# A change to a kernel

A Trainium2 kernel in raw Bass. Each change is traced through the code before it is run; then its result is given, and at the end why.

## The inputs

From the reference program:

~~~python
D_MODEL = 1024
BATCH = 1
SEQ = 256
DEPTH = 2
N_META = 16
N_HEADS = 16
N_KV_HEADS = 4
HEAD_DIM = 64
GROUP = N_HEADS // N_KV_HEADS
WINDOW = 128
BLOCK = 128
ATTN_SCALE = 1.0 / math.sqrt(HEAD_DIM)
Q_DIM = N_HEADS * HEAD_DIM
KV_DIM = N_KV_HEADS * HEAD_DIM
QKV_DIM = Q_DIM + 2 * KV_DIM
NEG_INF = -1e30
NUM_BUCKETS = 32
MAX_EXACT = NUM_BUCKETS // 2
MAX_DISTANCE = 128
RWKV_HEAD = 64
RWKV_HEADS = D_MODEL // RWKV_HEAD
D_DECAY_LORA = 64
D_AAA_LORA = 64
D_GATE_LORA = 160
GN_EPS = 64e-5
D_FF = int(round(8 * D_MODEL / 3 / 256)) * 256
N_EXPERTS = 8
TOP_K = 2
D_FF_EXPERT = 7 * D_MODEL // 2
ALPHA = (2 * DEPTH) ** 0.25
BETA = (8 * DEPTH) ** -0.25
LN_EPS = 1e-5
N_ATTN = (DEPTH + 1) // 2
N_RWKV = DEPTH // 2
kernel_name = "hybrid_swa_sink_rwkv7_moe_deepnorm"
~~~

The reference program's inputs, by name, type and shape:

~~~text
x: float32 [1, 256, 1024]
meta_tokens: float32 [16, 1024]
rel_bias: float32 [32, 16]
ln_mix_g: float32 [2, 1024]
ln_mix_b: float32 [2, 1024]
ln_ffn_g: float32 [2, 1024]
ln_ffn_b: float32 [2, 1024]
attn_w_qkv: float32 [1, 1024, 1536]
attn_b_qkv: float32 [1, 1536]
attn_sinks: float32 [1, 16]
attn_w_o: float32 [1, 1024, 1024]
rwkv_mu: float32 [1, 6, 1024]
rwkv_w0: float32 [1, 1024]
rwkv_w1: float32 [1, 1024, 64]
rwkv_w2: float32 [1, 64, 1024]
rwkv_a0: float32 [1, 1024]
rwkv_a1: float32 [1, 1024, 64]
rwkv_a2: float32 [1, 64, 1024]
rwkv_g1: float32 [1, 1024, 160]
rwkv_g2: float32 [1, 160, 1024]
rwkv_k_k: float32 [1, 1024]
rwkv_k_a: float32 [1, 1024]
rwkv_r_k: float32 [1, 16, 64]
rwkv_w_rkv: float32 [1, 3, 1024, 1024]
rwkv_lnx_g: float32 [1, 1024]
rwkv_lnx_b: float32 [1, 1024]
rwkv_w_o: float32 [1, 1024, 1024]
ffn_w_gu: float32 [1, 1024, 5632]
ffn_w_down: float32 [1, 2816, 1024]
moe_router: float32 [1, 1024, 8]
moe_w_gu: float32 [1, 8, 1024, 7168]
moe_w_down: float32 [1, 8, 3584, 1024]
~~~

## The kernel

This version passes the check below. Parts that the changes do not touch are left out, as marked.

~~~python
from contextlib import ExitStack
import numpy as np
import concourse.bass as bass
from concourse import mybir
from concourse.alu_op_type import AluOpType as ALU
F32, I32 = mybir.dt.float32, mybir.dt.int32
F32R = mybir.dt.float32r
ACT = mybir.ActivationFunctionType
AX = mybir.AxisListType
P = 128
D = 1024
KC = D // P
N_META, SEQ = 16, 256
# ... lines 14 to 16 left out
D_FF, D_FFE, EXPERTS = 2816, 3584, 8
# ... lines 18 to 106 left out
OUT_PIECE = D // QUADS
# ... lines 108 to 110 left out
BIG_EXPERT = BIG_GU + D_FFE * D // P // BIG
# ... lines 112 to 115 left out
CAP = 96
TOKENS = T - N_META
TT = TOKENS // P
PASSES = -(-TOKENS // CAP)
HALF = EXPERTS // 2 * CAP
JOBS = 2 * KC
X_BANK = [4, 5, 0, 1, 2, 3, 6, 7]
RT_LOGITS, RT_SEL, RT_EXP, RT_POS, RT_FLAG, RT_GATES = 1, 8, 10, 11, 13, 19
GN_NORMED, GN_SUM, GN_ROOT = 9, 17, 18
def gn_scaled(k):
    return GN_ROOT + (1 if k == 0 else 2 * k)
def gn_out(k):
    return GN_ROOT + (2 * k + 3 if k < KC - 1 else 2 * KC)
# ... lines 129 to 134 stand in the diff
BIG_SLOTS_AT, BIG_PUT, BIG_SCATTER = 0, 1, 1
BLK = 32
BLOCKS = CAP // BLK
MASKS = ["low2", "low2T", "upper_eq", "upper"] + [f"off{b}" for b in LEVELS] + ["eye64"]
def build(nc, A, OUT):
    ctx = ExitStack()
    with ctx:
        def sb(name, shape, dtype=F32):
            return ctx.enter_context(nc.sbuf_tensor(name, shape, dtype))
        def sem(name):
            return ctx.enter_context(nc.semaphore(name))
        ring = sb("ring", [P, SLOTS, TILES * P])
        h = sb("h", [P, KC, T])
        with nc.sbuf_tensor("z", [P, KC, T], F32) as z, nc.sbuf_tensor("sq", [P, KC, T], F32) as sq:
            pass
        z_r, sq_r = sb("z_rounded", [P, KC, T], F32R), sb("sq_rounded", [P, KC, T], F32R)
        rstd = sb("rstd", [P, T])
        eye = sb("eye", [P, P])
        ones_d = sb("ones_d", [P, P])
        same_head = sb("same_head", [P, P])
        mean_head = sb("mean_head", [P, P])
        vec = sb("vec", [P, N_VEC])
        wc = sb("wc", [P, KC, N_CH])
        flag = ctx.enter_context(nc.sbuf_tensor("flag", [P, 1], I32))
        with nc.sbuf_tensor("arena", [P, ARENA], F32) as arena, nc.sbuf_tensor("spare", [P, SPARE], F32) as spare:
            pass
        def rounded(name, start, shape):
            with ExitStack() as place:
                if start:
                    place.enter_context(nc.sbuf_tensor(f"before_{name}", [P, start], F32R))
# ... lines 165 to 170 stand in the diff
            v = memory[:, start:start + n]
            if len(shape) == 1:
                return v
# ... lines 174 to 186 left out
        def v_all(name, n=T):
            return vec[:, VCOL[name]:VCOL[name] + KC].unsqueeze(2).broadcast_to([P, KC, n])
# ... lines 189 to 254 left out
        x_all = sb("x_all", [P, KC, EXPERTS * CAP])
        hid_T = sb("hid_T", [P, GROUPS, BLOCKS, PIECE])
        hn_hi = sb("hn_hi", [P, TT, D], F32R)
        hn_lo = sb("hn_lo", [P, TT, D], F32R)
        ROWS_AT = KC * EXPERTS * CAP + GROUPS * BLOCKS * PIECE
        WORK_AT = ROWS_AT + 2 * TT * D
        experts = sb("experts", [P, ARENA - WORK_AT - 4 * TILES * P])
        w_hi = sb("w_hi", [P, 2, TILES * P], F32R)
        w_lo = sb("w_lo", [P, 2, TILES * P], F32R)
        put = sb("put", [P, EXPERTS, TOKENS], F32R)
        gates_hl = sb("gates_split", [P, TT, 2, EXPERTS], F32R)
        ones = sb("ones", [P, P])
        taken = [0]
        def next_of(*shape):
            taken[0] += int(np.prod(shape))
            return carve(taken[0] - int(np.prod(shape)), *shape, memory=experts)
        hid = next_of(BLOCKS, PIECE)
        y_rows = next_of(D)
        logits_T = y_rows[0:EXPERTS, 0:TOKENS]
        router = next_of(KC, EXPERTS)
        lg = next_of(TT, EXPERTS)
        cmp_a = next_of(TT, EXPERTS, EXPERTS)
        cmp_b = next_of(TT, EXPERTS, EXPERTS)
        before = next_of(EXPERTS, EXPERTS)
        sel = next_of(TT, EXPERTS)
        ex = next_of(TT, EXPERTS)
        top = next_of(TT)
        gates = next_of(TT, EXPERTS)
# ... lines 283 to 288 stand in the diff
        BIG_AT = ARENA - IN_ARENA * BIG
        assert WORK_AT + taken[0] <= BIG_AT and IN_ROWS * BIG <= 2 * TT * D
# ... lines 291 to 297 left out
        pick = sq_flat[:, 0:TT * EXPERTS * CAP].rearrange("p (t e c) -> p t e c", t=TT, e=EXPERTS)
        z_rows = z[:, :, :].rearrange("p k t -> p (k t)")[:, 0:TT * D].rearrange("p (t d) -> p t d", t=TT)
        gb = h[:, :, :].rearrange("p k t -> p (k t)")[:, 0:2 * D].rearrange("p (i d) -> p i d", i=2)
        stats, mean_var = rstd[:, 0:24].rearrange("p (t c) -> p t c", t=TT), rstd[:, 24:28].rearrange("p (t c) -> p t c", t=TT)
        off_mean, warm = rstd[:, 28:30], rstd[:, 30:31]
# ... lines 303 to 308 stand in the diff
        first_part, first_hi = [sem(f"first_slab_part{i}") for i in range(3)], sem("first_slab_quarters_rounded")
        part_hi, part_lo = sem("slab_quarters_rounded"), sem("slab_quarters_split")
# ... lines 311 to 340 left out
        scattered = sem("expert_out_scattered")
        zsum = [sem(f"residual{i}_added") for i in range(4)]
        z_front = [sem(f"residual{i}_six_tiles_summed") for i in range(3)]
# ... lines 344 to 352 left out
        pads = sem("pads_cleared")
# ... lines 354 to 358 left out
        rt_pe, rt_dve, rt_act = sem("router_products"), sem("router_vector_steps"), sem("router_scalar_steps")
        picked = sem("picks_built")
        yn_rounded, yn_split = sem("expert_out_rounded"), sem("expert_out_split")
        last_out = sem("blocks_of_last_expert_out_in_psum")
        y_moved_a, y_moved_v = sem("out_rows_moved_by_scalar"), sem("out_rows_moved_by_vector")
        slots_ps, slots_kept = sem("slot_gates_in_psum"), sem("slot_gates_kept")
        put_ps, put_kept = sem("puts_in_psum"), sem("puts_kept")
# ... lines 366 to 371 stand in the diff
            return ((6, 7, 5)[b], 0) if last else (6 + b // 2, OUT_PIECE * (b % 2))
        def moved(j, b, last=False):
            bank, at = out_at(b, last)
            return (y_rows[BLK * b:BLK * (b + 1), OUT_PIECE * j:OUT_PIECE * (j + 1)],
# ... lines 376 to 378 left out
        def _(sp):
# ... lines 380 to 391 left out
            def more_slabs(first, last, used):
                whole = -(-first // SLOTS), last // SLOTS
                for n in range(first, SLOTS * whole[0]):
                    sp.wait_ge(used, n - SLOTS + 1)
                    sp.dma_start(ring[:, n % SLOTS, :], A["slabs"][n, :, :]).then_inc(loaded[n % SLOTS], 16)
                with sp.Fori(*whole) as i:
                    for j in range(SLOTS):
                        sp.wait_ge(used, SLOTS * i + (j - SLOTS + 1))
                        sp.dma_start(ring[:, j:j + 1, :],
                                     A["slabs"][bass.ds(SLOTS * i + j, 1), :, :].rearrange("s p c -> p s c"))\
# ... lines 402 to 406 left out
            def load_big(j, n):
                sp.dma_start(big[j].unsqueeze(1), A["moe"][bass.ds(n, 1), :, :].rearrange("s p c -> p s c"))\
# ... lines 409 to 422 left out
            sp.wait_ge(rt_dve, RT_FLAG)
# ... lines 424 to 434 left out
            sp.dma_start(gb[:, :, :], A["last_norm"].unsqueeze(0).broadcast_to([P, 2, D])).then_inc(s_last_norm, 16)
            for c in range(4):
                t, at = last_part(c)
                sp.wait_ge(last_out_set, c + 1)
                sp.dma_start(OUT[:, t, at], z_rows[:, t, at]).then_inc(s_out, 16)
            sp.wait_ge(s_out, 16 * 4)
        @block.gpsimd
        def _(pool):
            pool.dma_start(bv[0:1, :], A["b_v"]).then_inc(s_bv, 16)
            pool.dma_start(sinks[:, :], A["sinks"].broadcast_to([P, HEADS])).then_inc(s_sinks, 16)
# ... lines 445 to 460 left out
            for tile, row, source, first, n in V_ROWS:
                rows = v_tail if source == 4 else vn[:, source, :]
                pool.dma_start(vn[row:row + n, tile, :], rows[first:first + n, :]).then_inc(s_vrows, 16)
# ... lines 464 to 483 left out
            def sum_front(l):
                cols = columns_of(l)
                pool.wait_ge(zsum[l], 2)
                pool.tensor_tensor(out=sq[:, KC - 1, cols], in0=z[:, 0, cols], in1=z[:, 1, cols], op=ALU.add)\
                    .then_inc(z_front[l], 1)
                for m in range(2, FRONT):
                    pool.wait_ge(zsum[l], m + 1)
                    pool.wait_ge(z_front[l], m - 1)
                    pool.tensor_tensor(out=sq[:, KC - 1, cols], in0=sq[:, KC - 1, cols], in1=z[:, m, cols], op=ALU.add)\
                        .then_inc(z_front[l], 1)
# ... lines 494 to 503 left out
            for part, c, *level in order:
                n, q = tokens_of(c), c % 2
                def mask(name):
                    i = MASKS.index(name)
                    return masks[:, i:i + 1, 0:n].broadcast_to([P, KC // 2, n])
                if part == "first":
                    for g in range(2):
                        at = (slice(None), slice(4 * g, 4 * g + 4), slice(0, n))
                        pool.wait_ge(c_dve, DV["b_ra", c, 0, g])
                        pool.tensor_tensor(out=ttm[q][at], in0=ltm[q][at], in1=mask("low2T"), op=ALU.mult)\
                            .then_inc(c_pool, 1)
                    for g in range(2):
                        at = (slice(None), slice(4 * g, 4 * g + 4), slice(0, n))
                        pool.wait_ge(c_pool, PV["ttm0", c, 0, g])
                        pool.tensor_tensor(out=ttm[q][at], in0=ttm[q][at], in1=mask("eye64"), op=ALU.add)\
                            .then_inc(c_pool, 1)
                elif part == "level":
                    for g in range(2):
# ... lines 522 to 524 left out
                        pool.tensor_tensor(out=otm[len(levels_done) % 2][at], in0=ltm[q][at],
                                           in1=mask(f"off{LEVELS[level[0]]}"), op=ALU.mult).then_inc(c_pool, 1)
                    levels_done.append((c, level[0]))
                elif part == "x" and c:
                    at = (slice(None), slice(None), slice(START[c], START[c] + n))
                    pool.tensor_tensor(out=z[at], in0=r_[at], in1=k_[at], op=ALU.mult).then_inc(rk_steps, 1)
                    pool.wait_ge(rk_steps, c)
                    pool.tensor_tensor(out=z[at], in0=z[at], in1=v_all("r_k", n), op=ALU.mult).then_inc(rk_set, 1)
            for m in range(KC):
                pool.wait_ge(gn_dve, GN_NORMED + m)
                pool.tensor_tensor(out=gated_y[:, m, TEXT], in0=r_[:, m, TEXT], in1=g_[:, m, TEXT], op=ALU.mult)\
                    .then_inc(gn_pool, 1)
            sum_front(2)
            pool.wait_ge(slab_used, SL_O2 + 1)
            pool.dma_start(router[:, :, :], A["router"]).then_inc(s_router, 16)
# ... lines 540 to 545 stand in the diff
                def mm(out, w, x, start, stop):
                    return pe.matmul(out, x, w, start=start, stop=stop) if tokens_stay else \
                        pe.matmul(out, w, x, start=start, stop=stop)
# ... lines 549 to 580 left out
            def layer_norm(l):
                cols = columns_of(l)
                n = (cols.stop - cols.start) // 4
                if l < 3:
                    pe.wait_ge(z_front[l], FRONT - 1)
                    mm = pe.matmul(PS[:, 0, cols], ones_d[:, :], sq[:, KC - 1, cols], start=True, stop=False)
                    if l == 0:
                        mm.then_inc(gu_free, 2)
                    for k in range(FRONT, KC):
                        pe.wait_ge(zsum[l], k + 1)
# ... lines 591 to 980 left out
            pe.wait_ge(rt_dve, RT_LOGITS)
# ... lines 982 to 988 left out
            pe.wait_ge(rt_dve, RT_SEL)
            for t in range(TT):
                for i in range(t + 1):
                    mm = pe.matmul(PS[:, 7, EXPERTS * t:EXPERTS * (t + 1)], ones[:, :] if i < t else tri[:, :],
                                   sel[:, i, :], start=i == 0, stop=i == t)
            mm.then_inc(rt_pe, 1)
            for t in range(TT):
                mm = pe.matmul(PS[0:1, 6, 32:32 + EXPERTS], ones[:, 0:1], sel[:, t, :], start=t == 0, stop=t == TT - 1)
            mm.then_inc(rt_pe, 1)
            keep_clock(14, 5)
            def gather(o):
                def rows_of(j, rows, first):
                    half, k = divmod(j, KC)
                    for t in range(TT):
                        mm = pe.matmul(PS[:, X_BANK[j % 8], 0:HALF], rows[:, t, P * k:P * k + P],
                                       pick[:, t, 4 * half:4 * half + 4, :].rearrange("p e c -> p (e c)"),
                                       start=first and t == 0, stop=not first and t == TT - 1)
# ... lines 1006 to 1013 left out
                for j in range(2, JOBS):
# ... lines 1015 to 1018 left out
                    if j == 6:
                        pe.wait_ge(rt_dve, RT_FLAG)
                    if j >= 8:
# ... lines 1022 to 1043 stand in the diff
                    to = put[0:CAP, e, P * t:P * (t + 1)]
# ... lines 1045 to 1052 stand in the diff
                            mm = pe.matmul(out(j, b), x(b), piece, start=first(b), stop=last, skip_group_check=True)
                    return mm
                def quad(j):
                    return slice(BLK * j, BLK * (j + 1))
# ... lines 1057 to 1066 stand in the diff
                        pe.wait_ge(rows_set, GROUPS * q + 1)
                    for c in range(2):
                        k = 2 * (i % PH) + c
                        mm = pieces(lambda j, b: PS[quad(j), bank + b, 0:PIECE],
                                    lambda b: x_all[:, k, CAP * e + BLK * b:CAP * e + BLK * (b + 1)],
                                    [(j, w[:, PIECE * (QUADS * c + j):PIECE * (QUADS * c + j + 1)]) for j in range(QUADS)],
                                    lambda b: k == 0, k == KC - 1)
# ... lines 1074 to 1080 stand in the diff
                        tiles.setdefault(t, []).append((j, w[:, OUT_PIECE * x:OUT_PIECE * (x + 1)]))
                    for t, parts in tiles.items():
                        g, c = divmod(t, KT)
                        if c == 0 and parts[0][0] == 0:
                            pe.wait_ge(hidT_set, GROUPS * q + (g + 1))
                        mm = pieces(lambda j, b: PS[quad(j), out_at(b, by_block)[0],
                                                    out_at(b, by_block)[1]:out_at(b, by_block)[1] + OUT_PIECE],
                                    lambda b: hid_T[:, g, b, BLK * c:BLK * (c + 1)], parts,
                                    lambda b: t == 0 and out_at(b, by_block)[1] == 0, t == GROUPS * KT - 1, blocks)
# ... lines 1090 to 1093 left out
                for i in range(BIG_GU if by_block else BIG_EXPERT):
                    pe.wait_ge(big_loaded[i % BIG_SLOTS], 16 * BIG_EXPERT // BIG_SLOTS * q + 16 * (i // BIG_SLOTS + 1))
                    w = big[i % BIG_SLOTS]
# ... lines 1097 to 1106 stand in the diff
                    for b in range(BLOCKS):
                        for i in range(BIG_GU, BIG_EXPERT):
                            if b == 0:
# ... lines 1110 to 1113 left out
                                mm.then_inc(last_out, 1)
                            elif b == BLOCKS - 1:
                                mm.then_inc(big_used, 1)
# ... lines 1117 to 1130 stand in the diff
                    scatter(EXPERTS * i + (EXPERTS - 1), EXPERTS - 1, 0)
                    scatter(EXPERTS * i + (EXPERTS - 1), EXPERTS - 1, 1)
        @block.scalar
        def _(act):
            def round_slab(n):
# ... lines 1136 to 1139 left out
                act.activation(w_hi[:, n % 2, :], ring[:, n % SLOTS, :], ACT.Copy).then_inc(hi_set, 1)
            def round_quarter(n, i):
# ... lines 1142 to 1145 left out
                act.activation(quarter(w_hi[:, n % 2, :], i), quarter(ring[:, n % SLOTS, :], i), ACT.Copy)\
                   .then_inc(hi_set if i == 3 else part_hi, 1)
            def layer_norm(l):
                cols = columns_of(l)
                for k in range(KC):
                    act.wait_ge(ln_dve[l], k + 1)
                    act.activation(sq[:, k, cols], z[:, k, cols], ACT.Square).then_inc(ln_act[l], 1)
# ... lines 1153 to 1165 left out
            for k in range(KC):
                if k == 4:
                    act.wait_ge(s_h0_rest, 16)
                act.activation(sq_r[:, k, :], h[:, k, :], ACT.Copy).then_inc(h_hi_set, 1)
# ... lines 1170 to 1181 left out
            act.activation(kx_last[:, :, 0:17], kx[:, :, 0:17], ACT.Copy).then_inc(qkv_kept, 1)
            act.activation(kx_last[:, :, 17:KN_MAX], kx[:, :, 65:T + 1], ACT.Copy).then_inc(qkv_kept, 1)
# ... lines 1184 to 1201 left out
            def keep_out(w):
# ... lines 1203 to 1205 left out
                act.activation(o_hi[:, m:m + 2, q0:q0 + qn],
                               PS[:, 4 + w % 2, 0:2 * qn].rearrange("p (m q) -> p m q", m=2), ACT.Copy).then_inc(o_kept, 1)
# ... lines 1208 to 1236 left out
            def round_hidden(f):
                act.wait_ge(gu_free, f + 3)
                act.activation(dh_hi[:, f, :], dh[:, f % 2, :], ACT.Copy).then_inc(dense_hi, 1)
# ... lines 1240 to 1251 left out
            def round_mix(i, ks):
                for k in ks:
                    act.wait_ge(mixed, 24 + 8 * i + k + 1)
                    act.activation(mix_hi[i][:, k, :], mix[i][:, k, :], ACT.Copy).then_inc(mix_hi_set, 1)
# ... lines 1256 to 1260 left out
            act.activation(hidden[64:128, 0, :], PS[64:128, 2, 0:T], ACT.Copy).then_inc(l1_kept, 1)
# ... lines 1262 to 1269 left out
            for j in range(12):
# ... lines 1271 to 1273 left out
                if j < 8:
                    act.wait_ge(slab_used, n + 1)
                    for m in (2 * j % 8, 2 * j % 8 + 1):
                        act.activation((v_, k_)[j // 4][:, m, :], PS[:, m, 0:T], ACT.Copy).then_inc(rkv_kept, 1)
# ... lines 1278 to 1302 left out
            for part, c, *level in order:
# ... lines 1304 to 1312 left out
                for g in range(2):
# ... lines 1314 to 1316 left out
                    if part == "first":
                        out, rows = bk_nat[q][:, :, heads, :], PS[:, 2 + g, :].rearrange("p (k m t) -> p k m t", k=2, m=4)
                    elif part == "level":
                        out, rows = um[:, heads, 0:n], rows[:, :, 0:n]
                    elif part == "y":
# ... lines 1322 to 1324 left out
                    act.activation(out, rows, ACT.Copy).then_inc(c_act, 1)
# ... lines 1326 to 1330 left out
            assert kept == len(AV)
            for m in range(KC):
                act.wait_ge(gn_dve, GN_NORMED + m)
                act.activation(sq[:, m, TEXT], r_[:, m, TEXT], ACT.Square).then_inc(gn_act, 1)
# ... lines 1335 to 1337 left out
            for k in range(KC):
                act.wait_ge(gn_dve, gn_out(k))
                act.activation(out_hi[:, k, TEXT], r_[:, k, TEXT], ACT.Copy).then_inc(out_hi_set, 1)
# ... lines 1341 to 1343 left out
            def round_rows(o):
                for t in range(TT):
                    act.wait_ge(hn_ps, TT * o + (t + 1))
                    act.activation(hn_hi[:, t, :].rearrange("p (b c) -> p b c", b=2), PS[:, 2 * t:2 * t + 2, :],
                                   ACT.Copy).then_inc(hn_hi_set, 1)
            def keep_gathered(o):
                for j in range(0, JOBS, 2):
                    half, k = divmod(j, KC)
# ... lines 1352 to 1360 stand in the diff
                        act.activation(put[0:CAP, 4 * c:4 * c + 4, :].rearrange("p (b e) t -> p b (e t)", b=2),
                                       PS[0:CAP, 4 + 2 * c:6 + 2 * c, :], ACT.Copy).then_inc(put_kept, 1)
                for g in range(GROUPS):
                    act.wait_ge(big_used, BIG_EXPERT * q + 2 * PH * g + PH)
# ... lines 1365 to 1379 stand in the diff
                    if b < BLOCKS - 1:
                        a = act.activation(*moved(2, b, True), ACT.Copy)
                    if b:
                        a.then_inc(y_moved_a, 1)
                act.wait_ge(y_moved_a, 2 * q + 2)
                round_rows_out(q, EXPERTS - 1)
            def round_rows_out(q, e):
                gate = slot_gate[0:CAP, e:e + 1]
                for i in range(2):
                    at = slice(GROUP * i, GROUP * (i + 1))
                    act.wait_ge(y_moved_a, 2 * q + (i + 1))
                    act.wait_ge(y_moved_v, 2 * q + (i + 1))
                    act.activation(yn_hi[0:CAP, at], y_rows[0:CAP, at], ACT.Copy, scale=gate).then_inc(yn_rounded, 1)
            def scale_rows(t):
                act.wait_ge(hn_split, t + 1)
                return act.activation(z_rows[:, t, :].rearrange("p (b c) -> p b c", b=2), PS[:, 2 * t:2 * t + 2, :],
                                      ACT.Copy, scale=ALPHA)
            def last_norm():
                act.wait_ge(last_dve, LAST_SCALED - 4)
                act.activation(mean_var[:, :, 1], mean_var[:, :, 1], ACT.Sqrt).then_inc(last_act, 1)
                for c in range(1, 4):
                    t, at = last_part(c)
                    act.wait_ge(last_dve, LAST_SCALED - 1)
                    act.activation(z_rows[:, t, at], z_rows[:, t, at], ACT.Identity, bias=off_mean[:, t:t + 1],
                                   scale=mean_var[:, t, 1:2]).then_inc(last_act, 1)
            round_rows(0)
            act.wait_ge(rt_dve, RT_EXP)
            act.activation(ex[:, :, :], ex[:, :, :], ACT.Exp).then_inc(rt_act, 1)
            scale_rows(0).then_inc(z_rows_set, 1)
            act.wait_ge(rt_act, 1)
            act.activation(hid[:, 0, 0:1], ex[:, 0, 0:1], ACT.Sigmoid)
# ... lines 1411 to 1418 stand in the diff
                    round_rows(i)
                    keep_gathered(i)
                    for e in range(EXPERTS):
                        expert(i, EXPERTS * i + e, e)
                    round_last_out(i, EXPERTS * i + (EXPERTS - 1))
            last_norm()
        @block.vector
        def _(dve):
            class Steps:
                def __init__(self, s, n=0):
                    self.s, self.n = s, n
                def step(self, ins):
                    self.n = self.n + 1
                    ins.then_inc(self.s, 1)
                    dve.wait_ge(self.s, self.n)
                def mark(self, ins):
                    self.n = self.n + 1
                    ins.then_inc(self.s, 1)
            tt = lambda o, a, b, op=ALU.mult: dve.tensor_tensor(out=o, in0=a, in1=b, op=op)
            def split_slab(n):
# ... lines 1439 to 1441 left out
                tt(w_lo[:, n % 2, :], ring[:, n % SLOTS, :], w_hi[:, n % 2, :].bitcast(F32), ALU.subtract)\
                    .then_inc(slab_taken, 1)
            def left(lo, x, hi, wait, value, done):
                dve.wait_ge(wait, value)
                tt(lo, x, hi.bitcast(F32), ALU.subtract).then_inc(done, 1)
            def residual(l, base, chunks, cols=slice(0, T), first_bank=0):
                slabs = KC * chunks // TILES
                for n in range(slabs):
                    dve.wait_ge(slab_used, base + n + 1)
                    for m in range(KC):
                        if (chunks * (m + 1) - 1) // TILES == n:
                            dve.scalar_tensor_tensor(out=z[:, m, cols], in0=h[:, m, cols], scalar=ALPHA,
                                                     in1=PS[:, (m + first_bank) % 8, cols],
                                                     op0=ALU.mult, op1=ALU.add).then_inc(zsum[l], 1)
                    if base + n + 2 < SL_MOE and n < slabs - 1:
                        split_slab(base + n + 2)
            def layer_norm(l):
                s = Steps(ln_dve[l])
                dve.wait_ge(ln_pe[l], 1)
                dve.wait_ge(zsum[l], 8 if l < 3 else 4 * EXPERTS + 1)
# ... lines 1462 to 1479 left out
            def split_normed(k):
                dve.wait_ge(h_hi_set, KC + k + 1)
                dve.wait_ge(ln_dve[0], 11 + k)
                dve.scalar_tensor_tensor(out=h_lo[:, k, :], in0=z[:, k, :], scalar=v_of("b0", k),
                                         in1=h_hi[:, k, :].bitcast(F32), op0=ALU.add, op1=ALU.subtract).then_inc(h_split, 1)
# ... lines 1485 to 1505 left out
            def split_out(w):
                t, m = UNITS[2 * w]
                q0, qn, kn = Q_TILES[t]
                left(o_lo[:, m:m + 2, q0:q0 + qn], PS[:, 4 + w % 2, 0:2 * qn].rearrange("p (m q) -> p m q", m=2),
                     o_hi[:, m:m + 2, q0:q0 + qn], o_kept, w + 1, o_split)
            dve.wait_ge(s_sinks, 16)
            for t, (q0, qn, kn) in enumerate(Q_TILES):
                dve.tensor_copy(bias_of(t)[0:qn, :, 0:1], sinks[0:qn, :].unsqueeze(2)).then_inc(s_sink_cols, 1)
# ... lines 1514 to 1539 left out
            for f in range(FT):
# ... lines 1541 to 1544 left out
                tt(gu[:, :], sg[:, :], PS[:, 2 * (f % 2), 0:T]).then_inc(dense_gate, 1)
                dve.wait_ge(dense_gate, f + 1)
                tt(dh[:, f % 2, :], gu[:, :], PS[:, 2 * (f % 2) + 1, 0:T]).then_inc(gu_free, 1)
# ... lines 1548 to 1558 left out
            def mixture(out, name, k):
                dve.scalar_tensor_tensor(out=out[:, k, :], in0=z[:, k, :], scalar=v_of(name, k),
                                         in1=h[:, k, :], op0=ALU.mult, op1=ALU.add).then_inc(mixed, 1)
# ... lines 1562 to 1593 left out
            def keep_r(m):
                dve.wait_ge(pre_act, PRE_A["e1"])
                dve.memset(r_[:, m, 0:N_META], 0.0)
                tt(r_[:, m, TEXT], PS[:, R_BANK[m], TEXT], e1[:, m, TEXT]).then_inc(r_kept, 1)
# ... lines 1598 to 1676 left out
            def step(ins):
                ins.then_inc(c_dve, 1)
                steps.append(ins)
# ... lines 1680 to 1685 left out
            for part, c, *level in order:
# ... lines 1687 to 1691 left out
                def one(g, product, out, a, b=None, op=ALU.mult, width=n):
                    def half(x):
# ... lines 1694 to 1780 left out
            s.step(tt(cmp_a[:, :, :, :], cmp_a[:, :, :, :], cmp_b[:, :, :, :], ALU.add))
            s.step(dve.tensor_reduce(out=sel[:, :, :], in_=cmp_a[:, :, :, :], axis=AX.X, op=ALU.add))
            s.step(dve.tensor_scalar(sel[:, :, :], sel[:, :, :], 2.0, None, ALU.is_lt))
            assert s.n == RT_SEL
            two = [P, TT, EXPERTS]
            s.step(dve.tensor_reduce(out=top[:, :], in_=lg[:, :, :], axis=AX.X, op=ALU.max))
            s.step(tt(ex[:, :, :], lg[:, :, :], top[:, :].unsqueeze(2).broadcast_to(two), ALU.subtract))
            assert s.n == RT_EXP
            def split_rows(o, t):
                dve.wait_ge(hn_hi_set, TT * o + (t + 1))
                two_banks = lambda x: x.rearrange("p (b c) -> p b c", b=2)
                tt(two_banks(hn_lo[:, t, :]), PS[:, 2 * t:2 * t + 2, :], two_banks(hn_hi[:, t, :]).bitcast(F32),
                   ALU.subtract).then_inc(hn_split, 1)
            def build_picks(first, half):
                four = [P, TT, EXPERTS // 2, CAP]
                at = slice(4 * half, 4 * half + 4)
                tt(pick[:, :, at, :], first.unsqueeze(1).unsqueeze(1).broadcast_to(four),
                   place[:, :, at].unsqueeze(3).broadcast_to(four), ALU.is_equal).then_inc(picked, 1)
            def keep_gathered(o):
                for j in range(1, JOBS, 2):
                    half, k = divmod(j, KC)
                    dve.wait_ge(x_ps, JOBS * o + (j + 1))
                    dve.tensor_copy(x_all[:, k, HALF * half:HALF * (half + 1)], PS[:, X_BANK[j % 8], 0:HALF])\
# ... lines 1804 to 1806 left out
            s.step(dve.scalar_tensor_tensor(out=place[:, :, :], in0=PS[:, 7, 0:TT * EXPERTS].rearrange("p (t e) -> p t e", t=TT),
                                            scalar=1.0, in1=sel[:, :, :], op0=ALU.add, op1=ALU.mult))
            assert s.n == RT_POS
            build_picks(numbers[:, 0:CAP], 0)
            split_rows(0, 1)
            dve.wait_ge(rt_pe, 4)
            s.step(dve.tensor_reduce(out=most[0:1, :], in_=PS[0:1, 6, 32:32 + EXPERTS], axis=AX.X, op=ALU.max))
            s.step(dve.tensor_scalar(flag[0:1, :], most[0:1, :], CAP + 1.0, None, ALU.is_ge))
            assert s.n == RT_FLAG
            build_picks(numbers[:, 0:CAP], 1)
            dve.wait_ge(rt_act, 1)
            s.step(tt(gates[:, :, :], ex[:, :, :], sel[:, :, :]))
            s.step(dve.tensor_reduce(out=top[:, :], in_=gates[:, :, :], axis=AX.X, op=ALU.add))
            s.step(dve.reciprocal(top[:, :], top[:, :]))
            s.step(tt(gates[:, :, :], gates[:, :, :], top[:, :].unsqueeze(2).broadcast_to(two)))
# ... lines 1822 to 1842 stand in the diff
                    if b == BLOCKS - 1:
                        y.then_inc(y_moved_v, 1)
                    y = dve.tensor_copy(*moved(3, b, True))
                dve.tensor_copy(*moved(2, BLOCKS - 1, True)).then_inc(y_moved_v, 1)
                split_rows_out(q, EXPERTS - 1)
# ... lines 1848 to 1869 stand in the diff
                    dve.wait_ge(gate_used, GROUPS * q + (g + 1))
                    dve.wait_ge(big_used, BIG_EXPERT * q + 2 * PH * (g + 1))
                    tt(hid, hid, PS[:, 3:3 + BLOCKS, 0:PIECE]).then_inc(rows_set, 1)
# ... lines 1873 to 1883 stand in the diff
                    add_out(EXPERTS * i - 1, 1)
                    split_rows(i, 0)
                    split_rows(i, 1)
                    build_picks(numbers[:, bass.ds(CAP * i, CAP)], 0)
                    build_picks(numbers[:, bass.ds(CAP * i, CAP)], 1)
                    keep_gathered(i)
# ... lines 1890 to 1899 stand in the diff
                for t in range(TT):
                    dve.wait_ge(last_dve, 4 * half + t + 1)
                    ins = dve.bn_stats(out=stats[:, t, 6 * half:6 * half + 6], in_=z_rows[:, t, GROUP * half:GROUP * (half + 1)])
                    if half and t:
                        s.step(ins)
                    else:
                        s.mark(ins)
            for t in range(TT):
                ins = dve.bn_aggr(out=mean_var[:, t, :], in_=stats[:, t, :])
                if t:
                    s.step(ins)
                else:
                    s.mark(ins)
            s.step(dve.tensor_scalar(mean_var[:, :, 1], mean_var[:, :, 1], LN_EPS, None, ALU.add))
            dve.wait_ge(s_last_norm, 16)
            first_rows, first_at = z_rows[:, 0, 0:GROUP], slice(0, GROUP)
            s.mark(dve.scalar_tensor_tensor(out=first_rows, in0=first_rows, scalar=mean_var[:, 0, 0:1], in1=gb[:, 0, first_at],
                                            op0=ALU.subtract, op1=ALU.mult))
            dve.wait_ge(last_act, 1)
            s.step(dve.reciprocal(mean_var[:, :, 1], mean_var[:, :, 1]))
            s.step(dve.scalar_tensor_tensor(out=off_mean, in0=mean_var[:, :, 0], scalar=-1.0, in1=mean_var[:, :, 1],
                                            op0=ALU.mult, op1=ALU.mult))
            assert s.n == LAST_SCALED - 1
            dve.scalar_tensor_tensor(out=first_rows, in0=first_rows, scalar=mean_var[:, 0, 1:2], in1=gb[:, 1, first_at],
                                     op0=ALU.mult, op1=ALU.add).then_inc(last_out_set, 1)
            for c in range(1, 4):
                t, at = last_part(c)
                dve.wait_ge(last_act, c + 1)
                s.step(tt(z_rows[:, t, at], z_rows[:, t, at], gb[:, 0, at]))
                tt(z_rows[:, t, at], z_rows[:, t, at], gb[:, 1, at], ALU.add).then_inc(last_out_set, 1)
# ... lines 1930 to 1946 left out
def constants():
# ... lines 1948 to 1956 left out
    same = (i[:, None] // 64 == i[None, :] // 64).astype(np.float32)
# ... lines 1958 to 1964 left out
    before = np.broadcast_to((np.arange(8)[None, :] < np.arange(8)[:, None]).astype(np.float32), (P, 8, 8))
# ... lines 1966 to 2029 left out
~~~

## The check

Each version is built for the chip and then run in the instruction-level simulator with its race detector on. The run must end, and the outputs must be finite and agree with the reference within bounds. A version can fail by a data race, a semaphore race, a deadlock, NaN or inf, wrong values, a read of memory that it has not written, or a refusal by the build. The simulator fills memory that was never written with NaN and refuses most reads of bytes that still belong to an earlier tile.

## Change 1, to the kernel above

~~~diff
--- before.py
+++ after.py
@@ -129,6 +129,8 @@
 LN_READY = 10
 LAST_SCALED = 15
 FRONT = 6
+LAST = EXPERTS - 1
+RT_ROWS = RT_GATES + 21
 ARENA = 28800
 SPARE = 2496
 NORM_BANK = [4, 4, 0, 4]
@@ -165,6 +167,8 @@
                 return place.enter_context(nc.sbuf_tensor(name, shape, F32R))
         PS = ctx.enter_context(nc.psum_tensor("PS", [P, 8, 512], F32))
         scratch = nc.dram_tensor("bias_lines", (HEADS, 2 * LINE), F32, kind="Internal").ap()
+        expert_rows = nc.dram_tensor("expert_rows", (1 + LAST * CAP, D), F32, kind="Internal").ap()
+        row_index = sb("row_index", [P, 2 * TT], I32)
         def carve(start, *shape, memory=arena):
             n = int(np.prod(shape))
             assert start + n <= memory.shape[1], (start, shape)
@@ -283,6 +287,8 @@
         place = next_of(TT, EXPERTS)
         slot_gate = next_of(EXPERTS)
         most = next_of(1)
+        row_gate = next_of(2, TT)
+        row_of = next_of(2, TT)
         places = next_of(PASSES * CAP + P)
         numbers = places[:, 0:PASSES * CAP]
         tri = places[:, PASSES * CAP:PASSES * CAP + P]
@@ -303,6 +309,7 @@
         def last_part(c):
             return c % TT, slice(GROUP * (c // TT), GROUP * (c // TT + 1))
         yn_hi, yn_lo = sq_flat[:, 0:D], sq_flat[:, D:2 * D]
+        fetched = sq[:, :, :].rearrange("p k t -> p (k t)")[:, 0:TT * D].rearrange("p (t d) -> p t d", t=TT)
         loaded = [sem(f"slab_loaded{j}") for j in range(SLOTS)]
         hi_set, slab_taken = sem("slab_rounded"), sem("slab_split")
         hi_free, slab_used = sem("rounded_weights_used"), sem("slab_multiplied")
@@ -366,6 +373,8 @@
         s_out = sem("out_stored")
         z_rows_set = sem("scaled_rows_of_tokens_set")
         s_last_norm = sem("last_norm_rows_loaded")
+        no_row, s_rows_out = sem("row_of_zeros_set"), sem("expert_rows_stored")
+        s_fetched, rows_added = sem("expert_rows_fetched"), sem("expert_rows_added")
         last_dve, last_act = sem("last_norm_vector_steps"), sem("last_norm_scalar_steps")
         last_out_set = sem("last_norm_parts_out")
         def out_at(b, last):
@@ -540,6 +549,23 @@
             pool.dma_start(before[:, :, :], A["before"]).then_inc(s_router, 16)
             pool.dma_start(places, A["places"][:, 0:PASSES * CAP + P]).then_inc(s_router, 16)
             pool.dma_start(ones[:, :], A["places"][:, PASSES * CAP + P:]).then_inc(s_router, 16)
+            pool.memset(y_rows[CAP:CAP + 1, :], 0.0).then_inc(no_row, 1)
+            pool.wait_ge(no_row, 1)
+            pool.dma_start(expert_rows[0:1, :], y_rows[CAP:CAP + 1, :]).then_inc(s_rows_out, 16)
+            for e in range(LAST):
+                pool.wait_ge(y_moved_a, 2 * e + 2)
+                pool.wait_ge(y_moved_v, 2 * e + 2)
+                pool.dma_start(expert_rows[1 + CAP * e:1 + CAP * (e + 1), :], y_rows[0:CAP, :]).then_inc(s_rows_out, 16)
+            pool.wait_ge(s_rows_out, 16 * (LAST + 1))
+            pool.wait_ge(rt_dve, RT_ROWS)
+            pool.wait_ge(put_ps, 1)
+            for i in range(2):
+                if i:
+                    pool.wait_ge(rows_added, TT)
+                for t in range(TT):
+                    pool.indirect_dma_start(out=fetched[:, t, :], out_offset=None, in_=expert_rows,
+                                            in_offset=bass.IndirectOffsetOnAxis(ap=row_index[:, TT * i + t:TT * i + t + 1], axis=0))\
+                        .then_inc(s_fetched, 16)
         @block.tensor
         def _(pe):
             def products(n, b, width, pieces, tokens_stay=False, before=None, whole=True):
@@ -1022,22 +1048,22 @@
                         pe.wait_ge(x_kept_v if j % 2 else x_kept_a, KC * o + (j // 2 - 3))
                     rows_of(j, hn_hi, True)
                     rows_of(j, hn_lo, False).then_inc(x_ps, 1)
-            def gates_of_slots(o):
+            def gates_of_slots(o, first):
                 pe.wait_ge(rt_dve, RT_GATES)
-                for e in range(EXPERTS):
+                for e in range(first, EXPERTS):
                     for t in range(TT):
                         mm = pe.matmul(PS[0:CAP, 4, 2 * EXPERTS * e:2 * EXPERTS * (e + 1)], pick[:, t, e, :],
                                        gates_hl[:, t, :, :].rearrange("p i e -> p (i e)"), start=t == 0, stop=t == TT - 1)
                 mm.then_inc(slots_ps, 1)
-            def slots_to_tokens(o):
+            def slots_to_tokens(o, first):
                 pe.wait_ge(slots_kept, o + 1)
-                for e in range(EXPERTS):
+                for e in range(first, EXPERTS):
                     for t in range(TT):
                         mm = pe.transpose(PS[0:CAP, 4 + e // 2, TOKENS * (e % 2) + P * t:TOKENS * (e % 2) + P * (t + 1)],
                                           pick[:, t, e, :].bitcast(F32), eye[:, :])
                 mm.then_inc(put_ps, 1)
             def scatter(q, e, part):
-                pe.wait_ge(yn_split, 2 * q + (part + 1))
+                pe.wait_ge(yn_split, 2 * q + (part + 1 - 2 * LAST))
                 bank = 4 + 2 * part
                 at = slice(GROUP * part, GROUP * (part + 1))
                 for t in range(TT):
@@ -1045,8 +1071,8 @@
                     pe.matmul(PS[:, bank + t, :], to, yn_hi[0:CAP, at], start=True, stop=False)
                     mm = pe.matmul(PS[:, bank + t, :], to, yn_lo[0:CAP, at], start=False, stop=True)
                 mm.then_inc(scattered, 1)
-            def expert(o, q, e):
-                by_block = e == EXPERTS - 1
+            def expert(o, q, e, stored=False):
+                by_block = e == LAST
                 def pieces(out, x, w, first, last, blocks=range(BLOCKS)):
                     for b in blocks:
                         for j, piece in w:
@@ -1057,10 +1083,10 @@
                 def gate_or_up(i, w):
                     phase, bank = i // PH, 3 * (i // PH % 2)
                     if i == PH:
-                        if e:
-                            pe.wait_ge(zsum[3], 4 * q - 2)
-                        else:
+                        if not e:
                             pe.wait_ge(put_kept, 2 * o + 2)
+                        elif not stored:
+                            pe.wait_ge(zsum[3], 4 * q - (2 + 4 * LAST))
                     if i % PH == 0 and phase == 2:
                         pe.wait_ge(gate_used, GROUPS * q + 1)
                     if i % PH == 0 and phase == 3:
@@ -1074,7 +1100,11 @@
                     return mm
                 def down(i, w, blocks=range(BLOCKS)):
                     if i == 0 and e and 0 in blocks:
-                        pe.wait_ge(zsum[3], 4 * q)
+                        if stored:
+                            pe.wait_ge(y_moved_a, 2 * q)
+                            pe.wait_ge(y_moved_v, 2 * q)
+                        else:
+                            pe.wait_ge(zsum[3], 4 * q - 4 * LAST)
                     first, tiles = BIG // OUT_PIECE * i, {}
                     for x in range(BIG // OUT_PIECE):
                         t, j = divmod(first + x, QUADS)
@@ -1097,10 +1127,10 @@
                     (gate_or_up(i, w) if i < BIG_GU else down(i - BIG_GU, w)).then_inc(big_used, 1)
                     if e == 0:
                         if i == BIG_SLOTS_AT:
-                            gates_of_slots(o)
+                            gates_of_slots(o, LAST if stored else 0)
                         if i == BIG_PUT:
-                            slots_to_tokens(o)
-                    elif i == BIG_SCATTER:
+                            slots_to_tokens(o, LAST if stored else 0)
+                    elif i == BIG_SCATTER and not stored:
                         scatter(q - 1, e - 1, 0)
                         scatter(q - 1, e - 1, 1)
                 if by_block:
@@ -1117,14 +1147,14 @@
                     keep_clock(14, 0).then_inc(big_used, 1)
             gather(0)
             for e in range(EXPERTS):
-                expert(0, e, e)
+                expert(0, e, e, stored=True)
             scatter(EXPERTS - 1, EXPERTS - 1, 0)
             scatter(EXPERTS - 1, EXPERTS - 1, 1)
             with pe.If(pe.value_load(flag[0:1, 0:1]) > 0):
                 with pe.Fori(1, PASSES) as i:
                     tokens_to_rows(0)
                     tokens_to_rows(1)
-                    pe.wait_ge(zsum[3], 4 * EXPERTS * i)
+                    pe.wait_ge(zsum[3], 4 * EXPERTS * i - 4 * LAST)
                     gather(i)
                     for e in range(EXPERTS):
                         expert(i, EXPERTS * i + e, e)
@@ -1352,9 +1382,15 @@
                     act.wait_ge(x_ps, JOBS * o + (j + 1))
                     act.activation(x_all[:, k, HALF * half:HALF * (half + 1)], PS[:, X_BANK[j % 8], 0:HALF],
                                    ACT.Copy).then_inc(x_kept_a, 1)
-            def expert(o, q, e):
-                if e:
-                    round_out(q - 1, e - 1)
+            def expert(o, q, e, stored=False):
+                if e and stored:
+                    move_out(q - 1, e)
+                elif e:
+                    move_out(q - 1)
+                    round_rows_out(q - 1, e - 1)
+                elif stored:
+                    act.wait_ge(put_ps, 1)
+                    act.activation(put[0:CAP, LAST, :], PS[0:CAP, 7, TOKENS:2 * TOKENS], ACT.Copy).then_inc(put_kept, 2)
                 else:
                     act.wait_ge(put_ps, o + 1)
                     for c in range(2):
@@ -1365,15 +1401,19 @@
                     if e or g:
                         act.wait_ge(hidT_set, GROUPS * q + g)
                     act.activation(hid, PS[:, 0:BLOCKS, 0:PIECE], ACT.Sigmoid).then_inc(gated, 1)
-            def round_out(q, e):
+            def move_out(q, stored=0):
                 act.wait_ge(big_used, BIG_EXPERT * q + BIG_EXPERT)
+                if stored:
+                    act.wait_ge(s_rows_out, 16 * stored)
                 for j in (0, 2):
                     for b in range(BLOCKS):
                         a = act.activation(*moved(j, b), ACT.Copy)
                     a.then_inc(y_moved_a, 1)
-                round_rows_out(q, e)
-            def round_last_out(o, q):
+            def round_last_out(o, q, stored=False):
                 act.activation(warm, warm, ACT.Sqrt)
+                if stored:
+                    act.wait_ge(s_rows_out, 16 * (LAST + 1))
+                    act.wait_ge(rows_added, 2 * TT)
                 for b in range(BLOCKS):
                     act.wait_ge(last_out, BLOCKS * o + (b + 1))
                     a = act.activation(*moved(0, b, True), ACT.Copy)
@@ -1411,8 +1451,8 @@
             scale_rows(1).then_inc(z_rows_set, 1)
             keep_gathered(0)
             for e in range(EXPERTS):
-                expert(0, e, e)
-            round_last_out(0, EXPERTS - 1)
+                expert(0, e, e, stored=True)
+            round_last_out(0, LAST, stored=True)
             act.wait_ge(rt_dve, RT_FLAG)
             with act.If(act.value_load(flag[0:1, 0:1]) > 0):
                 with act.Fori(1, PASSES) as i:
@@ -1822,21 +1862,48 @@
             s.step(dve.tensor_copy(gates_hl[:, :, 0, :], gates[:, :, :]))
             s.step(tt(gates_hl[:, :, 1, :], gates[:, :, :], gates_hl[:, :, 0, :].bitcast(F32), ALU.subtract))
             assert s.n == RT_GATES
-            def keep_slot_gates(o):
+            def keep_slot_gates(o, first):
                 dve.wait_ge(slots_ps, o + 1)
                 at = 2 * EXPERTS + 1
-                dve.tensor_copy(slot_gate[0:CAP, :], PS[0:CAP, 4, 0:at * EXPERTS - EXPERTS:at]).then_inc(pads, 1)
+                dve.tensor_copy(slot_gate[0:CAP, first:], PS[0:CAP, 4, at * first:at * EXPERTS - EXPERTS:at]).then_inc(pads, 1)
                 dve.wait_ge(pads, o + 1)
-                tt(slot_gate[0:CAP, :], slot_gate[0:CAP, :], PS[0:CAP, 4, EXPERTS:at * EXPERTS:at], ALU.add)\
-                    .then_inc(slots_kept, 1)
-            def split_out(q, e):
+                tt(slot_gate[0:CAP, first:], slot_gate[0:CAP, first:],
+                   PS[0:CAP, 4, EXPERTS + at * first:at * EXPERTS:at], ALU.add).then_inc(slots_kept, 1)
+            def move_out(q, stored=0):
                 dve.wait_ge(big_used, BIG_EXPERT * q + BIG_EXPERT)
+                if stored:
+                    dve.wait_ge(s_rows_out, 16 * stored)
                 for j in (1, 3):
                     for b in range(BLOCKS):
                         y = dve.tensor_copy(*moved(j, b))
                     y.then_inc(y_moved_v, 1)
-                split_rows_out(q, e)
-            def split_last_out(o, q):
+            def find_rows(s):
+                w = LAST
+                inside, at = cmp_a[:, :, 0, 0:w], cmp_a[:, :, 1, 0:w]
+                s.step(dve.scalar_tensor_tensor(out=inside, in0=place[:, :, 0:w], scalar=float(CAP), in1=sel[:, :, 0:w],
+                                                op0=ALU.is_le, op1=ALU.mult))
+                for e in range(w):
+                    s.mark(dve.tensor_scalar(cmp_a[:, :, 1, e], place[:, :, e], float(CAP * e), None, ALU.add))
+                dve.wait_ge(s.s, s.n)
+                s.step(tt(at, at, inside))
+                s.step(dve.tensor_reduce(out=row_of[:, 0, :], in_=at, axis=AX.X, op=ALU.max))
+                s.step(dve.tensor_reduce(out=row_of[:, 1, :], in_=at, axis=AX.X, op=ALU.add))
+                s.step(tt(row_of[:, 1, :], row_of[:, 1, :], row_of[:, 0, :], ALU.subtract))
+                s.step(dve.tensor_copy(row_index[:, :], row_of[:, :, :].rearrange("p i t -> p (i t)")))
+                for i in range(2):
+                    same = cmp_a[:, :, 2 + i, 0:w]
+                    s.step(tt(same, at, row_of[:, i, :].unsqueeze(2).broadcast_to([P, TT, w]), ALU.is_equal))
+                    s.step(tt(same, same, inside))
+                    s.step(tt(same, same, gates[:, :, 0:w]))
+                    s.step(dve.tensor_reduce(out=row_gate[:, i, :], in_=same, axis=AX.X, op=ALU.add))
+            def add_rows(i):
+                dve.wait_ge(s_fetched, 16 * TT * (i + 1))
+                for t in range(TT):
+                    dve.scalar_tensor_tensor(out=z_rows[:, t, :], in0=fetched[:, t, :], scalar=row_gate[:, i, t:t + 1],
+                                             in1=z_rows[:, t, :], op0=ALU.mult, op1=ALU.add).then_inc(rows_added, 1)
+            def split_last_out(o, q, stored=False):
+                if stored:
+                    dve.wait_ge(s_rows_out, 16 * (LAST + 1))
                 for b in range(BLOCKS):
                     dve.wait_ge(last_out, BLOCKS * o + (b + 1))
                     y = dve.tensor_copy(*moved(1, b, True))
@@ -1848,22 +1915,25 @@
             def split_rows_out(q, e):
                 for i in range(2):
                     at = slice(GROUP * i, GROUP * (i + 1))
-                    dve.wait_ge(yn_rounded, 2 * q + (i + 1))
+                    dve.wait_ge(yn_rounded, 2 * q + (i + 1 - 2 * LAST))
                     dve.scalar_tensor_tensor(out=yn_lo[0:CAP, at], in0=y_rows[0:CAP, at], scalar=slot_gate[0:CAP, e:e + 1],
                                              in1=yn_hi[0:CAP, at].bitcast(F32), op0=ALU.mult, op1=ALU.subtract)\
                        .then_inc(yn_split, 1)
             def add_out(q, part):
-                dve.wait_ge(scattered, 2 * q + (part + 1))
+                dve.wait_ge(scattered, 2 * q + (part + 1 - 2 * LAST))
                 for t in range(TT):
                     at = z_rows[:, t, GROUP * part:GROUP * (part + 1)]
                     tt(at, at, PS[:, 4 + 2 * part + t, :], ALU.add).then_inc(zsum[3], 1)
-            def expert(o, q, e):
-                if e:
-                    split_out(q - 1, e - 1)
+            def expert(o, q, e, stored=False):
+                if e and stored:
+                    move_out(q - 1, e)
+                elif e:
+                    move_out(q - 1)
+                    split_rows_out(q - 1, e - 1)
                     add_out(q - 1, 0)
                     add_out(q - 1, 1)
                 else:
-                    keep_slot_gates(o)
+                    keep_slot_gates(o, LAST if stored else 0)
                 for g in range(GROUPS):
                     dve.wait_ge(gated, GROUPS * q + (g + 1))
                     tt(hid, hid, PS[:, 0:BLOCKS, 0:PIECE]).then_inc(gate_used, 1)
@@ -1873,11 +1943,16 @@
                     dve.wait_ge(rows_set, GROUPS * q + (g + 1))
                     dve.transpose(hid_T[:, g, :, :].rearrange("p b c -> p (b c)"), hid.rearrange("p b c -> p (b c)"))\
                        .then_inc(hidT_set, 1)
+                    if e == 0 and g == 0 and stored:
+                        find_rows(s)
+                        assert s.n == RT_ROWS
+                    if e == LAST and stored:
+                        add_rows(g)
             keep_gathered(0)
             dve.wait_ge(z_rows_set, TT)
             for e in range(EXPERTS):
-                expert(0, e, e)
-            split_last_out(0, EXPERTS - 1)
+                expert(0, e, e, stored=True)
+            split_last_out(0, LAST, stored=True)
             with dve.If(dve.value_load(flag[0:1, 0:1]) > 0):
                 with dve.Fori(1, PASSES) as i:
                     add_out(EXPERTS * i - 1, 0)
@@ -1890,10 +1965,10 @@
                     for e in range(EXPERTS):
                         expert(i, EXPERTS * i + e, e)
                     split_last_out(i, EXPERTS * i + (EXPERTS - 1))
-                dve.wait_ge(scattered, 2 * EXPERTS * PASSES)
+                dve.wait_ge(scattered, 2 * EXPERTS * PASSES - 2 * LAST)
             s = Steps(last_dve)
             for half in range(2):
-                dve.wait_ge(scattered, 2 * (EXPERTS - 1) + (half + 1))
+                dve.wait_ge(scattered, half + 1)
                 for t in range(TT):
                     at = z_rows[:, t, GROUP * half:GROUP * (half + 1)]
                     s.mark(tt(at, at, PS[:, 4 + 2 * half + t, :], ALU.add))
~~~

### Trace

1. Hunks in order.
 - Constants: `LAST = 7`, `RT_ROWS = RT_GATES + 21`.
 - New DRAM tensor `expert_rows` (673 x 1024) and new SBUF tensor `row_index` [P, 4] I32, opened after `arena` and `spare`.
 - `row_gate`, `row_of` (4 floats each) join the `experts` carve. `fetched` views `sq` at floats 0:2048.
 - Semaphores `no_row`, `s_rows_out`, `s_fetched`, `rows_added`.
 - Pool: zero row, seven stores of `y_rows`, four indirect gathers.
 - PE: slot gates and puts from `first` on; waits on `zsum[3]` and `yn_split` lowered; no scatter of stored experts.
 - Scalar: one put slice kept, `move_out`, extra waits in `round_last_out`.
 - Vector: `find_rows`, `add_rows`, `move_out`, lowered counts.

2. Sizes. `k = 2 * (i % PH) + c` over KC = 8 gives PH = 4, and phases 0..3 give GROUPS = 2. PIECE = 3584/(4*2) = 448. BIG is 3584 and BIG_EXPERT is 16 + 8 = 24. Could `add_rows(g)` run past two fetch rounds? g is 0, 1 only, so it waits for 32 and 64, and Pool's four gathers give 64.

3. Slot gates with first = 7. PE writes bank 4 columns 112:128. The first read is `at * first:at * EXPERTS - EXPERTS:at` = 119:128:17, one column, which is 112 + 7. The second is 127:136:17, column 127 = 112 + 8 + 7. Both match expert 7. The transposes go to bank 4 + 3 = 7 at TOKENS. Scalar reads `PS[0:CAP, 7, TOKENS:2 * TOKENS]` and adds 2 to `put_kept`, which PE awaits as 2*0 + 2.

4. Banks without the removed scatters. Phase 1 of a stored expert writes banks 3, 4, 5 with no `zsum` wait. Who read them last? DVE's `tt(hid, hid, PS[:, 3:3 + BLOCKS...])`, followed by the transpose that increments `hidT_set`. PE's preceding down products waited for `GROUPS * q + 2`. Down's writes to banks 6, 7 are guarded by `y_moved_a` and `y_moved_v` at 2q; two marks per expert give exactly 2q after expert q - 1 is moved. These close.

5. Stores. `move_out(q - 1, e)` waits 16e on `s_rows_out`. For e = 1 this is only the zero row; for e = 2, 32 covers zero row and expert 0; for e = 7, 112 covers experts 0..5. The next store is issued only after both engines' marks, which follow their waits, so no later DMA fills a count, as the Trainium skill's DMA page warns for a shared semaphore. The last expert waits 128. Store reads partitions 0:96, all three 32-row blocks moved. Partition 96 holds the memset row, and `no_row` is awaited.

6. Row numbers. Assuming `numbers` starts at 1, as the compare with `place` = (count + 1)*sel implies, place 1..96 maps to row 96e + place. That is row 1 + 96e + slot, the stored row. Maximum index is 672, inside 673 rows. With one stored expert or none, the second index is 0, and multiplying by `inside` makes its gate 0. Steps: 1 + 7 + 1 + 2 + 1 + 1 + 8 = 21, so the assert holds. The seven marks are awaited before `at` is read.

7. Gathers. `fetched` overlays `pick` (floats 0:1536). Pool waits `put_ps` 1, set after PE's last pick read of pass 0. The second round waits `rows_added` 2. Scalar's `yn_hi` write waits `rows_added` 4; DVE's `yn_lo` follows its own adds and `yn_rounded`. `z_rows` was awaited by `z_rows_set`. Closed.

8. Shifted counts. `scatter` for q = 7: `yn_split` 14 + 1 - 14 = 1, the first increment. Fallback q = 9: `zsum[3]` 36 - 30 = 6 is four from q = 7 plus two from part 0 of q = 8; down waits 8. End: 48 - 14 = 34 = 2*(24 - 7) scatters. Tail waits 1 and 2. Consistent.

9. Space in `experts`. Printed carves with the eight new floats total about 3267, from WORK_AT = 6144 + 2688 + 4096 = 12928, giving 16195. With three slots BIG_AT is 28800 - 10752 = 18048. The assert would hold; the slot constant is left out.

10. Where does `row_index` land? `arena` and `spare` are opened and closed by `with ... : pass`, so their bytes are handed out again to later tensors. `rounded` relies on this: it opens `before_{name}` of `start` elements and then the tensor, so that the tensor sits at that arena offset. `x_all = sb(...)` and its followers rely on it too: `ROWS_AT` and `WORK_AT` are arena offsets for sequential allocations, and `ARENA - WORK_AT - 4 * TILES * P` is the size of `experts`. `z_rounded` and `sq_rounded` follow the same scheme. `row_index = sb(...)` is entered after that release and before `x_all`, and it stays open. It therefore takes at least 16 bytes at the arena's start.

11. Effect of that. Every later `sb` moves by at least 4 floats per partition, while `carve(start, ..., memory=arena)` keeps the old addresses. Every `rounded` tensor created afterwards moves as well. Sequential tensors keep their relative order, so `x_all`, `hid_T`, `hn_hi` and `experts` do not overlap each other. `put` moves away from the big slots at the arena's end, which is harmless. `row_index` itself is not overlaid by `x_all`.

12. Does an unmoved view touch a moved one while both are live? `IN_ROWS * BIG <= 2 * TT * D` says that a big slot lies in the row area that starts at ROWS_AT = 8832. If carved from `arena`, it starts at 8832, inside the last floats of `hid_T`: g = 1, b = 2, the last columns of c = 13. SP's weight DMA would then write them while DVE's transpose writes and PE's down products read them; `big_used` orders slot reuse, not `hid_T`. The definition of `big` is left out, as are the `rounded` calls of the attention and RWKV phases. Those phases mix `rounded` and carved buffers in one arena, so a moved tail can reach a live neighbour there too.

13. Other operands: the Pool operations touch no PSUM, and the memset starts at partition 96. The indirect DMA is issued from GpSimd, where the skill's DMA page places it. Nothing is refused there. Whether the `y_rows` bytes at partition 96 are free when Pool clears them rests on omitted lines.

14. Weighing. The new protocol closes in steps 3 to 8. The fault found is the allocation point of `row_index`, which displaces the overlay between carved arena views and later tensors. The likeliest form is two unordered accesses to a few shared bytes, met by the race detector before values are compared. The exact pair lies in omitted lines, so a pass stays possible. The forecast is a data race.

Verdict before the run: it fails with a data race (chance of passing: 36 in 100).

### Result

The version failed with a data race.

~~~text
RaceCondition: Single-core race (core 0)
WRITE(spare) without proper synchronization with prior op WRITE(w_lo) which is DVE instruction #15, but this WRITE is only synchronized with DVE instructions through #13. The current op is SDMA packets on SWDGE queue 0 (qPoolDynamic) engines 0,1,2,3,4,5,6,7,8,9,10,11,12,13,14,15 (#19 on engine 0).
Prior Instruction I-20007 : DVE TensorTensor wait:S[slab_multiplied]>=2 out=[dt.float32r@w_lo_set+2048:[[4096, 128], [1, 2048]]] in=[dt.float32@ring_set+6144:[[14336, 128], [1, 2048]], dt.float32@w_hi_set+2048:[[4096, 128], [1, 2048]]] op=AluOpType.subtract  update:S[slab_split]++1
Current Instruction I-427 :  PL DMACopy out=[dt.float32@spare_set:[[2496, 128], [1, 640]]] in=[dt.float32@in_masks_set:[[640, 128], [1, 640]]] queue=qPoolDynamic mode=Copy oob_is_err=True cce_op=AluOpType.bypass single_packet=False ant_dge_precooked=False  update:S[consts_loaded]+=16
~~~

## Trying a fix

Steps 10 and 11 found it. `row_index` pushes `w_lo` beyond 28800, so slot 1 (`w_lo_set+2048`, DVE #15, seen only through #13) ends inside `spare`, where Pool's 640-float mask load writes. `row_index` must follow the last overlay tensor, `ones`.

~~~diff
--- before.py
+++ after.py
@@ -169,5 +169,4 @@
         scratch = nc.dram_tensor("bias_lines", (HEADS, 2 * LINE), F32, kind="Internal").ap()
         expert_rows = nc.dram_tensor("expert_rows", (1 + LAST * CAP, D), F32, kind="Internal").ap()
-        row_index = sb("row_index", [P, 2 * TT], I32)
         def carve(start, *shape, memory=arena):
             n = int(np.prod(shape))
@@ -269,4 +268,5 @@
         gates_hl = sb("gates_split", [P, TT, 2, EXPERTS], F32R)
         ones = sb("ones", [P, P])
+        row_index = sb("row_index", [P, 2 * TT], I32)
         taken = [0]
         def next_of(*shape):
~~~

`w_lo` ends at 28800 again and every overlay keeps its old offset. After it, `put`, `gates_hl` and `ones` take 2048 + 32 + 128 = 2208 floats, so `row_index` needs 2208 to 2212 of the 2496 in `spare`. It is written only in expert 0, likely after the older users of those bytes. The first run stopped early, so a fault in the gathers or in the zero row at partition 96 may still show. A pass is more likely than not. Chance of passing: 72 in 100.

The patched version failed with a data race.

~~~text
RaceCondition: Serialization hazard (Pool instruction with Q7 core 6 writing SBUF partitions 96-111 then Pool instruction with Q7 core 0 writing SBUF partitions 96-111): the earlier instruction is Pool instruction #145 and engine Pool is only synchronized with Pool instructions through #144 when the current instruction issues; two Q7 cores both reading, or both writing, the same 16 SBUF partitions at the same time can corrupt data and hang the Pool engine (seen on trn2 hardware). Make the Pool engine wait for the earlier instruction's completion before it issues the current one.
Earlier instruction:
I-670 :  PL TensorTensor wait:S[residual2_six_tiles_summed]>=4 out=[dt.float32@sq_set+1920:[[2176, 128], [1, 256]]] in=[dt.float32@sq_set+1920:[[2176, 128], [1, 256]], dt.float32@z_set+1376:[[2176, 128], [1, 256]]] op=AluOpType.add  update:S[residual2_six_tiles_summed]++1
Current instruction:
[cut]
~~~

### A second try, on top of the first

The first fault is gone: `w_lo` and `spare` no longer appear, and a fault it hid now shows. Pool #145 is the last add of `sum_front(2)`, at m = 5: its own wait is for 4, and its increment brings `z_front[2]` to 5. Its core 6 writes partitions 96-111. The current instruction is cut, but the change's `pool.memset(y_rows[CAP:CAP + 1, :], 0.0)` starts at partition 96, so core 0 serves it there. Pool waits next for `slab_used`, which does not cover the add, and is synchronized only through #144. The memset needs a wait for the count FRONT - 1 = 5. Placed directly before it, the wait leaves the router loads unchanged. The other printed Pool compute starts at partition 0, and `no_row` is awaited before the store.

~~~diff
--- before.py
+++ after.py
@@ -550,4 +550,5 @@
             pool.dma_start(places, A["places"][:, 0:PASSES * CAP + P]).then_inc(s_router, 16)
             pool.dma_start(ones[:, :], A["places"][:, PASSES * CAP + P:]).then_inc(s_router, 16)
+            pool.wait_ge(z_front[2], FRONT - 1)
             pool.memset(y_rows[CAP:CAP + 1, :], 0.0).then_inc(no_row, 1)
             pool.wait_ge(no_row, 1)
~~~

The five adds of `sum_front(2)` bring `z_front[2]` to 5, so the wait covers #145 and can always be met; no increment is added or moved. Earlier Pool computes are covered through #144, and only DMAs follow the memset. What has not yet run is the zero row's bytes at partition 96, the seven stores, `find_rows`, the gathers and the lowered counts. Their counts close on recount, but the `experts` bytes rest on left-out lines. Chance of passing: 73 in 100.

The patched version passed the check.

The patched version passed the simulator check; it was not run on a chip. The run of the first try shows that moving `row_index` removed the `w_lo` and `spare` race, the run of the second that `z_front[2]` at 5 before the memset closes the Pool hazard. Both are cures: the gathers and stores remain, and the memset gives up only its overlap with the last add. That older users of the `spare` tail come earlier was a guess at left-out lines, and no race was reported there. The first try says that `row_index` must follow `ones`, which is too strict: opened before `arena` it would shift the region and its overlays together.

## Why change 1 failed

Tensors are allocated one after another over released bytes, while views of `arena` and `spare` stay put. The code's allocations decide this: 6144 + 2688 + 4096 + 7680 + 4096 + 4096 = 28800, so before the change `w_lo` ended exactly at `ARENA`.

The second rule is in the Trainium skill's page "GPSIMD Engine Reference": consecutive Pool instructions are no barrier between Q7 cores. Cores are counted from the operand's start partition, so a change of start partition hands the same 16 partitions to another core. Before the change, the printed Pool computes all started at partition 0.

A chip would be exposed to the first. In the first, a DMA and DVE share bytes, so mask or weight remainders can be lost. In the second, the detector finds no order between two cores' writes to the same partitions (neither was run there).

The trace in hindsight. Steps 10 and 11 decided it: "It therefore takes at least 16 bytes at the arena's start" is the cause. The pair was missed, though. Step 11 looked at order among the moved tensors and at `put`, but did not add the sizes to 28800. Step 12's `hid_T` and big-slot pair rests on the left-out definition of `big`; the failing run stopped earlier and does not settle it. Step 13 noted that the memset starts at partition 96 and asked only whether its bytes are free, not which Q7 core serves them. So step 14's "The new protocol closes in steps 3 to 8" went too far: the memset was not ordered after the last add of `sum_front(2)`. The run of the first try stopped on that second hazard, and the patched version reports no race on those bytes.

To carry over. When a tensor is added among allocations that overlay a released region, sum the later allocations up to the region's end and see which neighbour the last one now crosses into; compare every moved tensor with the views that stay put as well. Open the new tensor before the region, or behind the last overlay tensor where the bytes are free.
